# A change to a kernel

A Trainium2 kernel in Tile. Each change is traced through the code before it is run; then its result is given, and at the end why.

## The inputs

From the reference program:

~~~python
D_MODEL = 1024
BATCH = 1
SEQ = 256
DEPTH = 1
EPS = 1e-6
NEG_INF = -1e30
FORCE_SCORE = 1e9
ROPE_THETA = 500000.0
Q_BLOCK = 128
A_HEADS = 8
A_KV_HEADS = 2
A_HEAD_DIM = 64
A_ROPE_DIM = A_HEAD_DIM // 4
CMP_LEN = 32
CMP_STRIDE = 16
CMP_HIDDEN = 256
SLC_LEN = 64
SLC_TOPK = 16
WINDOW = 512
A_WIDTH = A_HEADS * A_HEAD_DIM
A_KV_WIDTH = A_KV_HEADS * A_HEAD_DIM
B_HEADS = 8
Q_LORA = 256
KV_LORA = 128
B_NOPE = 64
B_ROPE = 32
B_V = 64
B_QK = B_NOPE + B_ROPE
B_WIDTH = B_HEADS * B_V
MIX_WIDTH = A_WIDTH + B_WIDTH
IN_SIZES = (A_WIDTH, A_KV_WIDTH, A_KV_WIDTH, A_KV_WIDTH, A_KV_WIDTH, A_KV_WIDTH, A_KV_WIDTH,
            3 * A_HEADS, Q_LORA, KV_LORA, B_ROPE)
IN_WIDTH = sum(IN_SIZES)
P_HEADS = 8
N_KEYS = 128
N_EXPERTS = N_KEYS * N_KEYS
P_KEY_DIM = 256
P_TOPK = 16
P_CHUNK = 128
kernel_name = 'hybrid_nsa_mla_peer_layer'
~~~

The reference program's inputs, by name, type and shape:

~~~text
x: float32 [1, 256, 1024]
positions: int32 [1, 256]
norm1_gain: float32 [1, 1024]
w_in: float32 [1, 1024, 1720]
nsa_q_gain: float32 [1, 64]
nsa_kc_gain: float32 [1, 64]
nsa_ks_gain: float32 [1, 64]
nsa_kw_gain: float32 [1, 64]
cmp_pos: float32 [1, 32, 64]
cmp_k_w1: float32 [1, 2048, 256]
cmp_k_w2: float32 [1, 256, 64]
cmp_v_w1: float32 [1, 2048, 256]
cmp_v_w2: float32 [1, 256, 64]
mla_q_lora_gain: float32 [1, 256]
mla_w_uq: float32 [1, 256, 768]
mla_kv_lora_gain: float32 [1, 128]
mla_w_ukv: float32 [1, 128, 1024]
mla_q_gain: float32 [1, 96]
mla_k_gain: float32 [1, 96]
out_gain_a: float32 [1, 512]
out_gain_b: float32 [1, 512]
w_out: float32 [1, 1024, 1024]
norm2_gain: float32 [1, 1024]
peer_w_q: float32 [1, 1024, 2048]
peer_sub_keys: float32 [1, 8, 2, 128, 128]
peer_u: float32 [1, 16384, 1024]
peer_v: float32 [1, 16384, 1024]
~~~

## The kernel

This version passes the check below. Parts that the changes do not touch are left out, as marked.

~~~python
import numpy as np
import concourse.bacc as _bacc
import concourse.bass as bass
import concourse.tile as tile
from concourse import mybir
from concourse.bass_utils import run_bass_kernel_spmd
F32 = mybir.dt.float32
F32R = mybir.dt.float32r
F16 = mybir.dt.float16
BF16 = mybir.dt.bfloat16
I32 = mybir.dt.int32
U32 = mybir.dt.uint32
# ... lines 13 to 36 left out
P_G2 = 8
# ... lines 38 to 60 left out
    for tt in range(2):
# ... lines 62 to 72 left out
def body(tc, nc, ap, dbg=None):
    V, A, T, G, S = nc.vector, nc.scalar, nc.tensor, nc.gpsimd, nc.sync
# ... lines 75 to 78 left out
    with ExitStack() as ctx:
        pool = lambda name, bufs, **k: ctx.enter_context(tc.tile_pool(name=name, bufs=bufs, **k))
        cst = pool("cst", 1)
# ... lines 82 to 87 left out
        def slot(i, name, dt=F32):
            return big.tile([128, 4096], dt, tag="b%d" % i, name=name)
# ... lines 90 to 102 left out
        def bank(name, tag="ps"):
            return ps.tile([128, 512], F32, tag=tag, name=name, bufs=4 if tag == "ps" else 2)
        def accum(name):
            return acc.tile([128, 512], F32, tag="acc", name=name)
        nraw = [0]
        def raw(name, mixed=False):
            nraw[0] += 1
            t = "raw" if not mixed else ("raw", "lo", "lo", "raw", "lo", "raw", "lo")[nraw[0] % 7]
            return (rawp if t == "raw" else ring).tile([128, 1024], F32, tag=t, name=name)
        def small(shape, name, dt=F32, bufs=None):
            return sm.tile(shape, dt, tag=name, name=name, bufs=bufs or 2)
# ... lines 114 to 117 left out
        def rsqrt(out, ss, n, p=128, m=1):
            x = small([128, 16], "rs_x")[:p, :m]
            V.tensor_scalar(x, ss, 1.0 / n, EPS, op0=ALU.mult, op1=ALU.add)
            G.tensor_tensor(out, x, mhalf[:p, :m], op=ALU.pow)
        mhalf = cst.tile([128, 16], F32, name="mhalf")
        G.memset(mhalf, -0.5)
        fe = slot(0, "fe")
        r_tsf = Ring(fe[:, 0:1024], 512, 2)
        r_rt1 = Ring(fe[:, 1024:1536], 256, 2)
        r_rt2 = Ring(fe[:, 1536:2048], 256, 2)
        r_sq = Ring(fe[:, 2048:3072], 512, 2)
        r_pc = Ring(fe[:, 3072:3328], 128, 2)
        r_cqn = Ring(fe[:, 3328:4096], 384, 2)
        xx = slot(1, "xx")
# ... lines 132 to 134 left out
        con = cst.tile([128, C_N], F32, name="con")
        ident = con[:, C_ID:C_ID + 128]
        one = con[:, C_ONE:C_ONE + 1]
        pp = cst.tile([128, P_N], F32, name="pp")
        posi = cst.tile([128, 3], I32, name="posi")
        iot = cst.tile([128, 128, 4], F16, name="iot")
        posf = cst.tile([128, 3], F32, name="posf")
        xnT = cst.tile([128, 8, 2, 256], F32R, name="xnT", tag="xT")
        wsm = slot(5, "wsm")
# ... lines 144 to 150 left out
        cm = slot(6, "cm")
# ... lines 152 to 154 left out
        hg = cm[:, 3072:3328].rearrange("p (v f n) -> p v f n", v=2, f=2)
# ... lines 156 to 163 left out
        scrB = slot(7, "scrB")
# ... lines 165 to 170 left out
        misc = cst.tile([128, 120], F32, name="misc")
# ... lines 172 to 175 left out
        qkB = slot(4, "qkB")
# ... lines 177 to 181 left out
        vB = ring.tile([128, 1024], F32, tag="hi", name="vB").rearrange("p (t n) -> p t n", t=2)
        PT = [ring.tile([128, 1024], F32, tag="hi", name="PT") for k in range(2)]
        r_PT = Ring2([t[:, q * 512:(q + 1) * 512] for t in PT for q in range(2)])
        tsls = [slice(tt * 128, (tt + 1) * 128) for tt in range(2)]
        offs = np.cumsum([0] + [8 * g for g in WIN_GROUPS])
        class Side:
            def __init__(self, depth):
                self.depth, self.todo, self.live, self.i = depth, [], [], 0
            def add(self, *units):
                self.todo += units
            def step(self, n=1):
                for _ in range(n):
                    if self.i >= len(self.live):
                        self.i = 0
                        if self.todo and len(self.live) < self.depth:
                            self.live.append(self.todo.pop(0))
                    if not self.live:
                        return
                    if next(self.live[self.i], "end") == "end":
                        self.live.pop(self.i)
                    else:
# ... lines 203 to 208 stand in the diff
        def load_pack(src, w, name):
            r = [raw(name, True)[:, :4 * w] for q in range(2)]
            for q in range(2):
                S.dma_start(out=r[q], in_=src[:, q * 4 * w:(q + 1) * 4 * w])
            return r
        def split_pack(r, i, w, name):
# ... lines 215 to 232 stand in the diff
            for kk in range(2):
                b = bank("tx")
                for k in range(4):
                    c = kk * 4 + k
                    T.transpose(b[:, k * 128:(k + 1) * 128], src[:, c * 128:(c + 1) * 128], ident)
                yield
                f = ring_f().rearrange("p (k n) -> p k n", k=4)
                fs.append(f)
                V.tensor_tensor(f, b.rearrange("p (k n) -> p k n", k=4),
                                pp[:, gain_col + kk * 4:gain_col + kk * 4 + 4, None].broadcast_to((128, 4, 128)), op=ALU.mult)
                A.activation(out=dst[:, kk * 4:kk * 4 + 4, 0, tt * 128:(tt + 1) * 128], in_=f, func=AF.Copy)
                yield
            for kk in range(2):
                V.tensor_tensor(dst[:, kk * 4:kk * 4 + 4, 1, tt * 128:(tt + 1) * 128], fs[kk],
                                dst[:, kk * 4:kk * 4 + 4, 0, tt * 128:(tt + 1) * 128].bitcast(F32), op=ALU.subtract)
        def mm_pack(o, tt, w, xT=xnT):
            hi, lo = w
            for n, (q, ww) in enumerate(((0, hi), (1, hi), (0, lo))):
                for k in range(8):
                    T.matmul(o, lhsT=xT[:, k, q, tsls[tt]], rhs=ww[:, k, :], start=(n == 0 and k == 0), stop=(n == 2 and k == 7))
                yield
# ... lines 254 to 256 left out
        def do(gen):
            for _ in gen:
                pass
        cosf, sinf, nsin = rope[:, 2, :], rope[:, 3, :], rope[:, 0, :]
        def rotate(X, H, half, col, step, p=128, dst=None):
            cv = cosf[:p, col * 16:(col + 1) * 16:step][:, None, None, :].broadcast_to((p, H, 2, half))
            sv = sinf[:p, col * 16:(col + 1) * 16:step][:, None, :].broadcast_to((p, H, half))
            nv = nsin[:p, col * 16:(col + 1) * 16:step][:, None, :].broadcast_to((p, H, half))
            t1 = r_rt1(H * 2 * half)[:p].rearrange("p (h a f) -> p h a f", h=H, a=2)
            t2 = r_rt2(H * 2 * half)[:p].rearrange("p (h a f) -> p h a f", h=H, a=2)
# ... lines 267 to 271 left out
            V.tensor_tensor(D, t1, t2, op=ALU.add)
        def rope_tables():
# ... lines 274 to 278 left out
            V.tensor_scalar(kf, kf, MAGIC, None, op0=ALU.add)
            V.tensor_scalar(kf, kf, MAGIC, None, op0=ALU.subtract)
            c1 = 6.28125
            c2 = float(np.float32(round((TWO_PI - c1) * 2 ** 20) / 2 ** 20))
            c3 = float(np.float32(TWO_PI - c1 - c2))
            for c in (c1, c2, c3):
                V.scalar_tensor_tensor(ang, kf, -c, ang, op0=ALU.mult, op1=ALU.add)
            V.tensor_scalar(ang, ang, PI_DOWN, -PI_DOWN, op0=ALU.min, op1=ALU.max)
            A.activation(out=sinf, in_=ang, func=AF.Sin)
            V.scalar_tensor_tensor(kf, ang, -1.0, ang, op0=ALU.mult, op1=ALU.max)
            V.tensor_scalar(kf, kf, -1.0, TWO_PI / 4, op0=ALU.mult, op1=ALU.add)
            A.activation(out=cosf, in_=kf, func=AF.Sin)
            V.tensor_scalar(nsin, sinf, -1.0, None, op0=ALU.mult)
        def low_post(tt, b):
            sq = r_sq()
            ss = small([128, 2], "l_ss")
            A.activation(out=sq[:, 0:256], in_=b[:, 0:256], func=AF.Square, accum_out=ss[:, 0:1])
            A.activation(out=sq[:, 256:384], in_=b[:, 256:384], func=AF.Square, accum_out=ss[:, 1:2])
            A.activation(out=sq[:, 384:416], in_=b[:, 384:416], func=AF.Square, accum_out=krss[:, tt:tt + 1])
            A.activation(out=gate[:, tt, :], in_=b[:, 416:440], func=AF.Exp, scale=-1.0)
            V.tensor_scalar(ss[:, 1:2], ss[:, 1:2], 2.0, None, op0=ALU.mult)
            rr = small([128, 2], "l_rr")
            rsqrt(rr, ss, 256.0, 128, 2)
            krg = small([128, 32], "krg")
            V.tensor_tensor(krg, b[:, 384:416], gBK[:, 64:96], op=ALU.mult)
            rotate(krg[:, None, :], 1, 16, tt, 1, dst=rkr[:, tt, None, :])
            V.tensor_scalar(cqn[tt][:, 0:256], b[:, 0:256], rr[:, 0:1], None, op0=ALU.mult)
            V.tensor_scalar(cqn[tt][:, 256:384], b[:, 256:384], rr[:, 1:2], None, op0=ALU.mult)
            V.tensor_scalar(gate[:, tt, :], gate[:, tt, :], 1.0, None, op0=ALU.add)
            V.reciprocal(gate[:, tt, :], gate[:, tt, :])
        kv6 = cm[:, 0:1024].rearrange("p (v g n c l) -> p v g n c l", v=2, g=2, n=16, c=8)
        def kv_T(w):
            b = bank("kvT")
            for v in range(2):
                for n, (q, ww) in enumerate(((0, w[0]), (1, w[0]), (0, w[1]))):
                    for k in range(8):
                        T.matmul(b[:, v * 256:(v + 1) * 256], lhsT=ww[:, k, v * 128:(v + 1) * 128], rhs=xnT[:, k, q, :],
# ... lines 316 to 318 left out
            for g in range(2):
                A.activation(out=kT2[0:64, :, g, :], in_=bv[g * 64:(g + 1) * 64, :, :], func=AF.Copy)
# ... lines 321 to 337 left out
        def b_proj(tt):
            tsl = tsls[tt]
            ssq = small([128, 16], "b_ss")
            rb = small([128, 16], "b_rs")
            bk = bank("bk")
            T.matmul(bk, lhsT=ckvT[:, tsl], rhs=wukv[:, 0:512], start=True, stop=True)
            sqk = r_sq()
            A.activation(out=sqk, in_=bk, func=AF.Square)
            bq = []
            for i in range(2):
                b = bank("bq%d" % i)
# ... lines 349 to 351 left out
                A.activation(out=sqb[:, i * 384:(i + 1) * 384], in_=b[:, :384], func=AF.Square)
            V.tensor_reduce(out=ssq[:, 8:16], in_=sqk.rearrange("p (h d) -> p h d", h=8), axis=AX.X, op=ALU.add)
            V.tensor_scalar(ssq[:, 8:16], ssq[:, 8:16], krss[:, tt:tt + 1], None, op0=ALU.add)
            yield
            bvv = bank("bv")
            T.matmul(bvv, lhsT=ckvT[:, tsl], rhs=wukv[:, 512:1024], start=True, stop=True)
            A.activation(out=vB[:, tt, :], in_=bvv, func=AF.Copy)
            V.tensor_reduce(out=ssq[:, 0:8], in_=sqb.rearrange("p (h d) -> p h d", h=8), axis=AX.X, op=ALU.add)
# ... lines 360 to 362 left out
            G.tensor_tensor(kn[:, :, 64:96], rkr[:, tt, None, :].broadcast_to((128, 8, 32)), rb[:, 8:16, None].broadcast_to((128, 8, 32)), op=ALU.mult)
            G.tensor_tensor(kn[:, :, 0:64], kn[:, :, 0:64], gBK[:, None, 0:64].broadcast_to((128, 8, 64)), op=ALU.mult)
# ... lines 365 to 370 left out
        def b_qkT(tt):
            for src, dst in ((kn, kTb), (qn, qTb)):
                for i in range(2):
                    bt = bank("bT")
                    for h in range(4):
                        T.transpose(bt[:96, h * 128:(h + 1) * 128], src[:, i * 4 + h, :], ident)
                    A.activation(out=dst[:96, i * 4:(i + 1) * 4, tsls[tt]], in_=bt[:96, :].rearrange("p (h t) -> p h t", h=4), func=AF.Copy)
                    yield
        def a_norm(tt, b, lo, hi):
            n = hi - lo
            qa = qas[tt][:, lo:hi, :]
            bv = b[:, :n * 64].rearrange("p (h d) -> p h d", h=n)
            ssq = small([128, 8], "a_ss")[:, :n]
            rb = small([128, 8], "a_rs")[:, :n]
            sq = r_sq()[:, :n * 64]
            A.activation(out=sq, in_=b[:, :n * 64], func=AF.Square)
            V.tensor_reduce(out=ssq, in_=sq.rearrange("p (h d) -> p h d", h=n), axis=AX.X, op=ALU.add)
            if n == 4:
                A.activation(out=vA[:, tt, :], in_=b[:, 256:512], func=AF.Copy)
            rsqrt(rb, ssq, 64.0, 128, n)
            yield
            V.tensor_tensor(qa, bv, rb[:, :, None].broadcast_to((128, n, 64)), op=ALU.mult)
            V.tensor_tensor(qa, qa, gA[:, lo:hi, :], op=ALU.mult)
            rotate(qa[:, :, 0:16], n, 8, tt, 2)
            yield
        def a_qT(tt):
            bt = bank("aT")
            for r in range(4):
                T.transpose(bt[:, r * 128:(r + 1) * 128], qas[tt][:, 2 * r:2 * r + 2, :], ident)
            A.activation(out=qTa[:, :, tsls[tt]], in_=bt.rearrange("p (r t) -> p r t", r=4), func=AF.Copy)
            yield
        def a_kT(tt):
            bt = bank("aT2")
            for r in range(2):
                T.transpose(bt[:, r * 128:(r + 1) * 128], qas[tt][:, 8 + 2 * r:10 + 2 * r, :], ident)
            A.activation(out=kTa[:, :, tsls[tt]], in_=bt[:, :256].rearrange("p (r t) -> p r t", r=2), func=AF.Copy)
            yield
        w1t = {}
        def load_w1():
            for v in range(2):
                for ch in range(4):
                    t = raw("w1", True)
                    S.dma_start(out=t, in_=ap["w1"][v][:, ch * 1024:(ch + 1) * 1024])
                    w1t[v, ch] = t.rearrange("p (c m) -> p c m", c=4)
        def hidden(v):
            b = bank("hid", "lg")
            for c in range(16):
                q = slice((c % 4) * 32, (c % 4 + 1) * 32)
                T.matmul(b[q, 0:256], lhsT=blk[:, v, c, :, :], rhs=w1t[v, c // 4][:, c % 4, :], start=(c < 4), stop=(c >= 12))
                if c % 4 == 3:
                    yield
            hs_ = r_sq()[:, 0:256]
            A.activation(out=hs_, in_=b[:, 0:256], func=AF.Copy)
            yield
            bt = bank("hidT")[:, 0:256]
            for half in range(2):
                T.transpose(bt[:, half * 128:(half + 1) * 128], hs_[:, half * 128:(half + 1) * 128], ident)
            for half in range(2):
                V.tensor_reduce(out=hg[:, v, half, :].rearrange("p (g n) -> p g n", g=2)[:, :, 0:16],
# ... lines 430 to 436 stand in the diff
                for half in range(2):
                    T.matmul(b2[:64, v * 64:(v + 1) * 64], lhsT=hg[:, v, half, :], rhs=w2[:, v, half, :], start=(half == 0), stop=(half == 1))
            ssc = small([64, 1], "c_ss")
            rsc = small([64, 1], "c_rs")
            A.activation(out=kc, in_=b2[:64, 0:64], func=AF.Square, accum_out=ssc)
            A.activation(out=vc, in_=b2[:64, 64:128], func=AF.Copy)
            rsqrt(rsc, ssc, 64.0, 64, 1)
            yield
            V.scalar_tensor_tensor(kc, b2[:64, 0:64], rsc, gKC[:64, :], op0=ALU.mult, op1=ALU.mult)
            rotate(kc[:, None, 0:16], 1, 8, 2, 2, p=64)
            for g in range(2):
                V.tensor_copy(Z[g * 32:(g + 1) * 32, g * 64:(g + 1) * 64], kc[g * 32:(g + 1) * 32, :])
            yield
            b3 = bank("kcT")
            T.transpose(b3[:, 0:64], Z, ident[:64, :64])
            T.matmul(b3[:, 64:128], lhsT=con[:64, C_SEL:C_SEL + 128], rhs=vc, start=True, stop=True)
            V.tensor_copy(kcT, b3[:, 0:64])
            V.tensor_tensor(VCb, b3[:, 64:128][:, None, :].broadcast_to((128, 8, 64)),
                            con[:, C_BLK:C_BLK + 8, None].broadcast_to((128, 8, 64)), op=ALU.mult)
            yield
        ev = [0]
        def evac(dst, src):
            ev[0] = (ev[0] + 1) % 3
            if ev[0] == 0:
                V.tensor_copy(dst, src)
            else:
                A.activation(out=dst, in_=src, func=AF.Copy)
        def finish(o, tt, ab):
            ov = o.rearrange("p (c t) -> p c t", c=4)
            s2 = r_sq().rearrange("p (c t) -> p c t", c=4)
            f = r_tsf().rearrange("p (c t) -> p c t", c=4)
            V.tensor_tensor(f, ov, pp[:, P_OG + ab * 4:P_OG + ab * 4 + 4, None].broadcast_to((128, 4, 128)), op=ALU.mult)
            h = mixT[:, ab * 4:ab * 4 + 4, 0, tsls[tt]]
            A.activation(out=h, in_=f, func=AF.Copy)
            V.tensor_tensor(mixT[:, ab * 4:ab * 4 + 4, 1, tsls[tt]], f, h.bitcast(F32), op=ALU.subtract)
            A.activation(out=s2, in_=ov, func=AF.Square)
            yield
            b = bank("o_ss")
            for c in range(4):
                T.matmul(b[:, 0:1], lhsT=s2[:, c, :], rhs=one, start=(c == 0), stop=(c == 3))
            rsqrt(ro[:, tt, ab:ab + 1], b[:, 0:1], 512.0, 128, 1)
            yield
        def unit_B(tt, hp, o):
            nk = 128 * (tt + 1)
            hb = 512 // nk
            nkc = tt + 1
            h0 = hp * hb
            b = bank("sB")
            bs = b.rearrange("p (h n) -> p h n", h=hb)
            for hh in range(hb):
                T.matmul(bs[:, hh, :], lhsT=qTb[:96, h0 + hh, tsls[tt]], rhs=kTb[:96, h0 + hh, :nk], start=(hh == 0), stop=False)
            T.matmul(bs[:, :, nk - 128:nk], lhsT=idb, rhs=trim[:, None, :].broadcast_to((128, hb, 128)), start=False, stop=True)
            nm = small([128, 4], "nmB", bufs=6)
            su = small([128, 4], "suB", bufs=6)
            V.tensor_reduce(out=nm[:, :hb], in_=bs, axis=AX.X, op=ALU.max, negate=True)
            yield
            P = r_P().rearrange("p (h n) -> p h n", h=hb)
            for hh in range(hb):
                A.activation(out=P[:, hh, :], in_=bs[:, hh, :], func=AF.Exp, bias=nm[:, hh:hh + 1], accum_out=su[:, hh:hh + 1])
            yield
            V.reciprocal(su[:, :hb], su[:, :hb])
            for hh in range(hb):
                V.tensor_scalar(P[:, hh, :], P[:, hh, :], su[:, hh:hh + 1], None, op0=ALU.mult)
            yield
            bt = bank("pTB")
            btv = bt.rearrange("p (h c q) -> p h c q", h=hb, c=nkc)
            for hh in range(hb):
                for c in range(nkc):
                    T.transpose(btv[:, hh, c, :], P[:, hh, c * 128:(c + 1) * 128], ident)
            pt = r_PT()
            evac(pt, bt)
            yield
            ptv = pt.rearrange("p (h c q) -> p h c q", h=hb, c=nkc)
            for c in range(nkc):
                for hh in range(hb):
                    h = h0 + hh
                    T.matmul(o[(h % 2) * 64:(h % 2) * 64 + 64, (h // 2) * 128:(h // 2 + 1) * 128],
                             lhsT=vB[:, c, h * 64:(h + 1) * 64], rhs=ptv[:, hh, c, :],
                             start=(h < 2 and c == 0), stop=(h >= 6 and c == nkc - 1))
            yield
            if h0 + hb == 8:
                yield from finish(o, tt, 1)
        held = {}
        def unit_A(tt, rr, g, o):
            nk = 128 * (tt + 1)
            nkc = tt + 1
            n2 = 2 * len(rr)
            gs = slice(g * 64, (g + 1) * 64)
            b = bank("sA")
            bs = b.rearrange("p (r b n) -> p r b n", r=len(rr), b=2)
            for i, r in enumerate(rr):
                T.matmul(bs[:, i], lhsT=qTa[gs, r, tsls[tt]], rhs=kTa[gs, :, :nk], start=(i == 0), stop=False)
# ... lines 529 to 556 left out
            for i, r in enumerate(rr):
# ... lines 558 to 564 left out
            if rr[-1] == 3:
                yield from finish(o, tt, 0)
        def open_A(o):
            T.matmul(o, lhsT=zer[:, 0:128], rhs=zer[:, None, 0:256].broadcast_to((128, 2, 256)), start=True, stop=False)
            yield
        def unit_C(tt, o):
            b = bank("sC")
            for r in range(4):
                T.matmul(b[:, r * 64:(r + 1) * 64], lhsT=qTa[:, r, tsls[tt]], rhs=kcT, start=True, stop=True)
            pc = r_pc().rearrange("p (m n) -> p m n", m=8)
            m8 = small([128, 8], "m8")
            V.tensor_tensor(pc, b[:, 0:256].rearrange("p (m n) -> p m n", m=8)[:, :, 0:16],
                            con[:, C_CMN + tt * 16:C_CMN + tt * 16 + 16][:, None, :].broadcast_to((128, 8, 16)), op=ALU.add)
            V.tensor_reduce(out=m8, in_=pc, axis=AX.X, op=ALU.max)
            V.tensor_tensor(pc, pc, m8[:, :, None].broadcast_to((128, 8, 16)), op=ALU.subtract)
            yield
            A.activation(out=pc, in_=pc, func=AF.Exp)
            yield
            V.tensor_reduce(out=m8, in_=pc, axis=AX.X, op=ALU.add)
            V.reciprocal(m8, m8)
            V.tensor_tensor(m8, m8, gate[:, tt, 0:8], op=ALU.mult)
            V.tensor_tensor(pc, pc, m8[:, :, None].broadcast_to((128, 8, 16)), op=ALU.mult)
            V.tensor_tensor(pc, pc, con[:, C_CM1 + tt * 16:C_CM1 + tt * 16 + 16][:, None, :].broadcast_to((128, 8, 16)), op=ALU.mult)
            yield
            bt = bank("pTC")
            T.transpose(bt[:, 0:128], pc, ident)
            pcT = cm[:, 512 + tt * 128:640 + tt * 128]
            V.tensor_copy(pcT, bt[:, 0:128])
            yield
            for r in range(4):
                T.matmul(o[:, r * 128:(r + 1) * 128], lhsT=VCb[:, 2 * r:2 * r + 2, :], rhs=pcT, start=False, stop=False)
            yield
        h = x
        hs = nc.dram_tensor("hs", (256, 1024), F32, kind="Internal").ap()
        with tc.manual_schedule():
# ... lines 600 to 602 left out
            win = {}
            def load_win(gi):
                win[gi] = load_pack(ap["win"][:, offs[gi]:offs[gi + 1]], WIN_GROUPS[gi], "win")
            def split_win(gi, halves=(0, 1)):
                if 0 in halves:
                    win[gi] = split_pack(win[gi], (2, 3)[gi % 2], WIN_GROUPS[gi], "win%d" % gi)
                for q in halves:
                    win[gi][1](q)
            G.memset(posi, 0)
            G.memset(cm[:, 2048:3328], 0.0)
# ... lines 613 to 628 left out
            A.activation(out=misc[:, 118:119], in_=mhalf[:, 0:1], func=AF.Square)
            ss1 = small([128, 2], "n_ss")
            rs1 = small([128, 2], "n_rs")
            for tt in range(2):
                A.activation(out=xs[:, tt, :], in_=x[:, tt, :], func=AF.Square, accum_out=ss1[:, tt:tt + 1])
                rsqrt(rs1[:, tt:tt + 1], ss1[:, tt:tt + 1], 1024.0, 128, 1)
                V.tensor_scalar(xs[:, tt, :], x[:, tt, :], rs1[:, tt:tt + 1], None, op0=ALU.mult)
            G.memset(Z, 0.0)
            G.memset(zer, 0.0)
            tx = [transposed_split(xs[:, tt, :], P_G1, xnT, tt, (r_tsf, Ring(scrB[:, 0:1024], 512, 2))[tt]) for tt in range(2)]
            win[0] = split_pack(win[0], 2, 256, "win0")
            next(tx[0])
            win[0][1](0, G)
# ... lines 642 to 654 stand in the diff
            V.tensor_scalar(gA[:, 0:8, :], gA[:, 0:8, :], 0.125, None, op0=ALU.mult)
            V.tensor_scalar(gB[:, 64:160], gB[:, 64:160], float(np.float32(96 ** -0.5)), None, op0=ALU.mult)
            V.tensor_copy(trim, con[:, C_TRI:C_TRI + 128])
            V.tensor_copy(idb, ident)
            V.tensor_copy(iot, con[:, C_IOTA:C_IOTA + 128, None].broadcast_to((128, 128, 4)))
            cqn = [r_cqn(), r_cqn()]
            lows = [accum("low"), accum("low")]
            for tt in range(2):
                do(mm_pack(lows[tt][:, 0:256], tt, win[0][0]))
            load_win(3)
            split_win(2)
            for tt in range(2):
                do(mm_pack(lows[tt][:, 256:440], tt, win[1][0]))
# ... lines 668 to 670 left out
            kv = kv_T(win[2][0])
            next(kv), next(kv), next(kv)
            b_T(0)
            do(kv)
# ... lines 675 to 679 left out
            aq = [accum("aq"), accum("aq")]
            next(bp[0])
            do(mm_pack(aq[0][:, 0:256], 0, win[3][0]))
            next(bp[0])
            next(bl)
            do(mm_pack(aq[1][:, 0:256], 1, win[3][0]))
            load_win(6)
            split_win(5)
            next(bp[0])
            do(mm_pack(aq[0][:, 256:512], 0, win[4][0]))
            next(bp[1])
            next(bp[1])
            do(mm_pack(aq[1][:, 256:512], 1, win[4][0]))
            do(b_qkT(0))
            load_w1()
            split_win(6)
            next(bp[1])
            an = [a_norm(tt, aq[tt], 0, 8) for tt in range(2)]
            next(an[0])
# ... lines 699 to 781 stand in the diff
                rs = small([128, 1], "n2_rs")
                V.tensor_reduce(out=ss, in_=s4[tt], axis=AX.X, op=ALU.add)
                rsqrt(rs, ss, 1024.0, 128, 1)
# ... lines 785 to 806 stand in the diff
        big.release()
        bpool = pool("bp", 1, reuse_waits="tile")
        B = bpool.tile([128, 128, 256], F32, name="B")
        Bf = B.rearrange("p j t -> p (j t)")
        qT = Bf[:, 64 * 256:80 * 256].rearrange("p (m t) -> p m t", m=16)
        keys = Bf[:, 80 * 256:88 * 256]
        sqq = Bf[:, 88 * 256:92 * 256]
        tk = Bf[:, 96 * 256:112 * 256]
        sc = Bf[:, 112 * 256:128 * 256].rearrange("p (t m n) -> p t m n", t=2, m=16)
        cand = tk[:, 0:2048].rearrange("p (h a b) -> p h a b", h=8, a=16)
# ... lines 817 to 826 left out
        rq = cst.tile([128, 16], F32, name="rq")
        idx = cst.tile([128, 2, 256], F16, name="idx")
        gf = cst.tile([128, 2, 256], F16, name="gf")
        S.dma_start(out=keys, in_=ap["keys"])
        state = {"done": 0, "routed": 0, "scores": 0}
        NQ, NU = 16, 128
        N = NQ + 2 * NU
        raws, parts, pend = {}, {}, {}
        def load(s):
            if s >= N:
                return
            r = raw("raw")
            if s < NQ:
                src = ap["wq"][:, s * 1024:(s + 1) * 1024]
            elif s < NQ + NU:
                src = ap["u"][s - NQ]
            else:
                src = ap["v"][:, (s - NQ - NU) * 1024:(s - NQ - NU + 1) * 1024]
            S.dma_start(out=r, in_=src)
            raws[s] = r
        def split(s):
            if s >= N:
                return
            src = raws.pop(s)
            hi = ring.tile([128, 1024], F32R, tag="hi", name="hi")
            lo = ring.tile([128, 1024], F32R, tag="lo", name="lo")
            A.activation(out=hi, in_=src, func=AF.Copy)
            e = G if (s < NQ + NU and s % 2) else V
            e.tensor_tensor(lo, src, hi.bitcast(F32), op=ALU.subtract)
            parts[s] = (hi, lo)
# ... lines 857 to 859 left out
        def wsplit(j):
            w = ring.tile([128, 2, 256], F32R, tag="w", name="w", bufs=2)
            A.activation(out=w[:, 0, :], in_=B[:, j, :], func=AF.Copy)
            V.tensor_tensor(w[:, 1, :], B[:, j, :], w[:, 0, :].bitcast(F32), op=ALU.subtract)
            wparts[j] = w
        def xproj(out, s):
            hi, lo = parts.pop(s)
            hv = hi.rearrange("p (k m) -> p k m", k=8)
            lv = lo.rearrange("p (k m) -> p k m", k=8)
            for q in range(2):
                for k in range(8):
                    T.matmul(out, lhsT=hv[:, k, :], rhs=xtT[:, k, q, :], start=(k == 0 and q == 0), stop=False)
            for k in range(8):
                T.matmul(out, lhsT=lv[:, k, :], rhs=xtT[:, k, 0, :], start=False, stop=(k == 7))
        def topk_steps(tt):
            for m in range(16):
                while m >= state["scores"]:
# ... lines 877 to 889 left out
            for q in range(2):
                hs_ = slice(q * 4, q * 4 + 4)
                V.tensor_tensor(cand[:, hs_], tv[:, hs_, 0, :, None].broadcast_to((128, 4, 16, 16)), tv[:, hs_, 1, None, :].broadcast_to((128, 4, 16, 16)), op=ALU.add)
# ... lines 893 to 988 left out
        with tc.manual_schedule():
# ... lines 990 to 996 left out
            for s in range(NQ):
# ... lines 998 to 1011 left out
                def scores(m2=m2, sqv=sqv):
                    for tt in range(2):
                        T.matmul(bss[:, tt * 8 + m2:tt * 8 + m2 + 1], lhsT=sqv[:, tt * 128:(tt + 1) * 128], rhs=one, start=True, stop=True)
                    bs = bank("s")
# ... lines 1016 to 1020 left out
                    A.activation(out=sc[:, :, 2 * m2:2 * m2 + 2, :], in_=bs.rearrange("p (t m n) -> p t m n", t=2, m=2), func=AF.Copy)
# ... lines 1022 to 1025 left out
            for s in range(NQ, NQ + NU):
# ... lines 1027 to 1029 left out
                if s % 2 == 0:
                    b = bank("a")
                xproj(b[:, (s % 2) * 256:(s % 2) * 256 + 256], s)
                if j == 126:
                    for _ in work:
# ... lines 1035 to 1040 left out
                if s % 2:
# ... lines 1042 to 1044 left out
                    if td < 256:
                        A.activation(out=dst[:, :, td:], in_=bv[:, :, td:], func=AF.Gelu_apprx_tanh)
                    if td > 0:
                        if j < 127:
                            a = ring.tile([128, 2, 256], F32, tag="w", name="gl", bufs=2)
                        else:
                            a = raw("gl")[:, 0:512].rearrange("p (j t) -> p j t", j=2)
                        A.activation(out=a[:, :, :td], in_=bv[:, :, :td], func=AF.Gelu_apprx_tanh)
# ... lines 1053 to 1056 left out
            ya = [[bank("y") for n in range(2)] for tt in range(2)]
            for s in range(NQ + NU, N):
# ... lines 1059 to 1063 left out
                (hi, lo), wh = parts.pop(s), wparts.pop(j)
                for tt in range(2):
                    tsl = slice(tt * 128, (tt + 1) * 128)
                    for q, src in ((0, hi), (0, lo), (1, hi)):
                        for n in range(2):
                            T.matmul(ya[tt][n], lhsT=wh[:, q, tsl], rhs=src[:, n * 512:(n + 1) * 512],
                                     start=(j == 0 and q == 0 and src is hi), stop=(j == 127 and q == 1))
        hr = [raw("hr") for tt in range(2)]
        for tt in range(2):
            S.dma_start(out=hr[tt], in_=hs[tt * 128:(tt + 1) * 128, :])
        for tt in range(2):
            for n in range(2):
                hv = hr[tt][:, n * 512:(n + 1) * 512]
                V.scalar_tensor_tensor(hv, ya[tt][n], 1.0 / GSCALE, hv, op0=ALU.mult, op1=ALU.add)
                S.dma_start(out=ap["out"][tt * 128:(tt + 1) * 128, n * 512:(n + 1) * 512], in_=hv)
IN_SIZES = (512, 128, 128, 128, 128, 128, 128, 24, 256, 128, 32)
def layout(x, positions, norm1_gain, w_in,
# ... lines 1081 to 1085 left out
    n = np.asarray
    off = np.cumsum((0,) + IN_SIZES)
# ... lines 1088 to 1093 left out
    w = n(w_in)[0].reshape(8, 128, -1)
    win = np.concatenate([w[:, :, g].transpose(1, 0, 2).reshape(128, -1) for g in groups], axis=1)
    col = lambda v, k: n(v)[0].reshape(k, 128).T
    oga = n(out_gain_a)[0].reshape(2, 4, 64).transpose(0, 2, 1).reshape(128, 4)
    pp = np.concatenate([col(norm1_gain, 8), col(norm2_gain, 8), oga, col(out_gain_b, 4),
                         col(mla_q_lora_gain, 2), col(mla_kv_lora_gain, 1),
                         n(cmp_pos)[0].reshape(16, 128).T], axis=1)
    rows = np.concatenate([n(v)[0] for v in (nsa_q_gain, nsa_ks_gain, nsa_kw_gain, nsa_kc_gain, mla_q_gain, mla_k_gain)])[None, :]
    wukv = n(mla_w_ukv)[0].reshape(128, 8, 2, 64).transpose(0, 2, 1, 3).reshape(128, 1024)
    wu = np.concatenate([n(mla_w_uq)[0].reshape(2, 128, 768).transpose(1, 0, 2).reshape(128, 1536), wukv], axis=1)
    w1 = np.stack([n(m)[0].reshape(16, 128, 256).transpose(1, 0, 2).reshape(128, 4096) for m in (cmp_k_w1, cmp_v_w1)])
    w2 = np.stack([n(m)[0].reshape(2, 128, 64).transpose(1, 0, 2) for m in (cmp_k_w2, cmp_v_w2)], axis=1).reshape(128, 256)
# ... lines 1106 to 1112 stand in the diff
    v = n(peer_v)[0].reshape(128, 131072)
    d = dict(x=n(x)[0], pos=n(positions), con=_constants(), pp=pp, rows=rows, win=win, wu=wu, w1=w1, w2=w2,
             wout=wout, wq=wq, keys=keys, u=u, v=v)
    return {k: np.ascontiguousarray(a) for k, a in d.items()}
def kernel(x, positions, norm1_gain, w_in,
           nsa_q_gain, nsa_kc_gain, nsa_ks_gain, nsa_kw_gain,
           cmp_pos, cmp_k_w1, cmp_k_w2, cmp_v_w1, cmp_v_w2,
           mla_q_lora_gain, mla_w_uq, mla_kv_lora_gain, mla_w_ukv, mla_q_gain, mla_k_gain,
           out_gain_a, out_gain_b, w_out,
           norm2_gain, peer_w_q, peer_sub_keys, peer_u, peer_v):
    arrays = layout(x, positions, norm1_gain, w_in,
# ... lines 1124 to 1134 left out
    return np.asarray(r.results[0]["out"]).reshape(1, 256, 1024)
~~~

## The check

Each version is built for the chip and then run in the instruction-level simulator with its race detector on. The run must end, and the outputs must be finite and agree with the reference within bounds. A version can fail by a data race, a semaphore race, a deadlock, NaN or inf, wrong values, a read of memory that it has not written, or a refusal by the build. The simulator fills memory that was never written with NaN and refuses most reads of bytes that still belong to an earlier tile. Tile gives a tile its slot at its first write; tiles of one tag take their slots in the order in which the code first writes them, while other ready work may be reordered; a deadlock over slots is found when the kernel is built. The race detector takes semaphore waits and drains, with what follows from them, as order. Queue order serves between TensorE's matmuls and transposes, except in the row-tile case below; on another engine it does not order a compute instruction's write after an earlier compute instruction's read, whatever the distance. It also counts as data races, when nothing orders them, two engines on one PSUM bank and 32-partition quadrant, reads included; two matmuls from different row tiles of one tiling mode into one bank and quadrant; and two Pool instructions in which different Q7 cores both read or both write the same 16 partitions, the cores being counted from each operand's start partition. A wait on an engine's compute instruction covers its earlier compute instructions. Most reads of SBUF or PSUM bytes last written under another tensor's name are refused, padding included.

## Change 1, to the kernel above

~~~diff
--- before.py
+++ after.py
@@ -203,6 +203,9 @@
                         self.i += 1
             def has(self, u):
                 return u in self.todo or u in self.live
+            def until(self, u):
+                while self.has(u):
+                    self.step()
             def drain(self):
                 while self.todo or self.live:
                     self.step()
@@ -215,18 +218,25 @@
             d = slot(i, name, F32R)
             hi, lo = d[:, :8 * w], d[:, 2048:2048 + 8 * w]
             out = (hi.rearrange("p (k n) -> p k n", k=8), lo.rearrange("p (k n) -> p k n", k=8))
-            def half(q, e=None, lo_now=True, hi_now=True):
+            def part(q, e=None, what="hl"):
+                cs = slice(q * 2 * w, (q + 1) * 2 * w)
+                src = r[q // 2][:, (q % 2) * 2 * w:(q % 2 + 1) * 2 * w]
+                if "h" in what:
+                    A.activation(out=hi[:, cs], in_=src, func=AF.Copy)
+                if "l" in what:
+                    (e or G).tensor_tensor(lo[:, cs], src, hi[:, cs].bitcast(F32), op=ALU.subtract)
+            def half(q, e=None, what="hl"):
                 cs = slice(q * 4 * w, (q + 1) * 4 * w)
-                if hi_now:
+                if "h" in what:
                     A.activation(out=hi[:, cs], in_=r[q], func=AF.Copy)
-                if not lo_now:
+                if "l" not in what:
                     return
                 if (e or (V, G)[q]) is V:
                     V.tensor_tensor(lo[:, cs], r[q], hi[:, cs].bitcast(F32), op=ALU.subtract)
                 else:
-                    for u in range(2):
-                        us = slice(cs.start + u * 2 * w, cs.start + (u + 1) * 2 * w)
-                        G.tensor_tensor(lo[:, us], r[q][:, u * 2 * w:(u + 1) * 2 * w], hi[:, us].bitcast(F32), op=ALU.subtract)
+                    part(2 * q, G, "l")
+                    part(2 * q + 1, G, "l")
+            half.part = part
             return out, half
         def transposed_split(src, gain_col, dst, tt, ring_f):
             fs = []
@@ -430,7 +440,16 @@
                                 in_=bt[:, half * 128:(half + 1) * 128].rearrange("p (c g n) -> p g n c", c=4, g=2), axis=AX.X, op=ALU.add)
             yield
         def compress_out():
-            A.activation(out=hg, in_=hg, func=AF.Gelu_apprx_tanh)
+            t = r_sq()[:, 0:256].rearrange("p (v f n) -> p v f n", v=2, f=2)
+            A.activation(out=t, in_=hg, func=AF.Square)
+            V.tensor_scalar(t, t, 0.044715, 1.0, op0=ALU.mult, op1=ALU.add)
+            V.tensor_tensor(t, t, hg, op=ALU.mult)
+            V.tensor_scalar(t, t, -2.0 * (2.0 / np.pi) ** 0.5, 80.0, op0=ALU.mult, op1=ALU.min)
+            yield
+            A.activation(out=t, in_=t, func=AF.Exp)
+            V.tensor_scalar(t, t, 1.0, None, op0=ALU.add)
+            V.reciprocal(t, t)
+            V.tensor_tensor(hg, hg, t, op=ALU.mult)
             yield
             b2 = bank("cmp2")
             for v in range(2):
@@ -642,13 +661,13 @@
             next(tx[0])
             next(tx[0])
             next(tx[0])
-            win[0][1](1, lo_now=False)
+            win[0][1](1, None, "h")
             next(tx[1])
             next(tx[1])
             next(tx[1])
             next(tx[1])
             do(tx[0])
-            win[0][1](1, V, hi_now=False)
+            win[0][1](1, V, "l")
             do(tx[1])
             split_win(1)
             rope_tables()
@@ -699,83 +718,29 @@
             next(an[1])
             do(bl)
             side = Side(6)
-            ak = [bank("ak", "lg"), bank("ak", "lg")]
-            do(mm_pack(ak[0][:, 0:256], 0, win[5][0]))
-            do(an[0])
-            do(mm_pack(ak[1][:, 0:256], 1, win[5][0]))
-            do(b_qkT(1))
-            do(an[1])
-            mixT = slot(3, "mix", F32R).rearrange("p (c s t) -> p c s t", c=8, s=2)
-            oB = [accum("oB"), accum("oB")]
-            side.add(*[unit_B(tt, hp, oB[1 - tt]) for tt in (1, 0) for hp in range(4 if tt else 2)])
-            for tt in range(2):
-                for _ in mm_pack(ak[tt][:, 256:512], tt, win[6][0]):
-                    side.step(2)
-                do(a_norm(tt, ak[tt], 8, 12))
             wos = {}
             wo_slot = (2, 7, 4, 6)
+            hx = [raw("hx") for tt in range(2)]
+            s4 = [small([128, 4], "n2_s4") for tt in range(2)]
             def load_wo(n):
                 wos[n] = load_pack(ap["wout"][:, n * 2048:(n + 1) * 2048], 256, "wo")
             def split_wo(n):
                 wos[n] = split_pack(wos[n], wo_slot[n], 256, "wo%d" % n)
-            hid = hidden(0)
-            for i, _ in enumerate(hid):
-                if i in (1, 2):
-                    do(a_qT(i - 1))
-                if i in (4, 5):
-                    do(a_kT(i - 4))
-                side.step(2)
-            load_wo(0)
-            hid = hidden(1)
-            for i, _ in enumerate(hid):
-                side.step(2)
-            load_wo(1)
-            def flow(n):
-                for _ in range(n):
-                    side.step()
-                    tick[0] += 1
-                    if tick[0] % 4 == 0:
-                        next(wo_parts, None)
-            def wo_all():
-                for n in range(3):
-                    split_wo(n)
-                    for q in range(2):
-                        wos[n][1](q)
-                        yield
-                    if n < 2:
-                        load_wo(n + 2)
-            tick = [0]
-            wo_parts = wo_all()
-            oA = [accum("oA"), accum("oA")]
-            side.add(open_A(oA[0]))
-            ua = [unit_A(1, (r,), g, oA[0]) for r in range(4) for g in range(2)]
-            side.add(*ua[:4])
-            co = compress_out()
-            next(co)
-            for i in range(3):
-                side.step(8)
-                next(co)
-            side.add(unit_C(1, oA[0]))
-            side.add(*ua[4:])
-            side.add(open_A(oA[1]), unit_C(0, oA[1]))
-            side.add(*[unit_A(0, rr, g, oA[1]) for rr in ((0, 1), (2, 3)) for g in range(2)])
-            while side.has(ua[-1]):
-                flow(1)
-            xtT = cst.tile([128, 8, 2, 256], F32R, name="xtT", tag="xT")
+                for q in range(4):
+                    wos[n][1].part(q)
+                    yield
             def wo_mm(tt, n, ab):
                 o = bank("wo", "lg")[:, 0:256]
-                hi, lo = wos[n][0]
+                hi, lo = wos[(1 - ab) * 2 + n // 2][0]
                 for m, (q, ww) in enumerate(((0, hi), (1, hi), (0, lo))):
                     for c in range(4):
-                        cc = ab * 4 + c
-                        T.matmul(o, lhsT=mixT[:, cc, q, tsls[tt]], rhs=ww[:, cc, :], start=(m == 0 and c == 0), stop=(m == 2 and c == 3))
+                        T.matmul(o, lhsT=mixT[:, ab * 4 + c, q, tsls[tt]], rhs=ww[:, (n % 2) * 4 + c, :],
+                                 start=(m == 0 and c == 0), stop=(m == 2 and c == 3))
                     yield
                 hv = h[:, tt, n * 256:(n + 1) * 256]
                 V.scalar_tensor_tensor(hv, o, ro[:, tt, ab:ab + 1], hv, op0=ALU.mult, op1=ALU.add)
                 if ab == 0:
                     A.activation(out=hx[tt][:, n * 256:(n + 1) * 256], in_=hv, func=AF.Square, accum_out=s4[tt][:, n:n + 1])
-            hx = [raw("hx") for tt in range(2)]
-            s4 = [small([128, 4], "n2_s4") for tt in range(2)]
             def norm2(tt):
                 S.dma_start(out=hs[tt * 128:(tt + 1) * 128, :], in_=h[:, tt, :])
                 ss = small([128, 1], "n2_ss")
@@ -785,22 +750,74 @@
                 for q in range(4):
                     qs = slice(q * 256, (q + 1) * 256)
                     V.tensor_scalar(hx[tt][:, qs], h[:, tt, qs], rs, None, op0=ALU.mult)
+            def beside(gen, n):
+                for _ in gen:
+                    side.step(n)
+            oB = [accum("oB"), accum("oB")]
+            ub = [unit_B(tt, hp, oB[tt]) for tt in (0, 1) for hp in range(4 if tt else 2)]
+            ak = [bank("ak", "lg"), bank("ak", "lg")]
+            side.add(*ub[:2])
+            beside(mm_pack(ak[0][:, 0:256], 0, win[5][0]), 1)
+            do(an[0])
+            beside(mm_pack(ak[1][:, 0:256], 1, win[5][0]), 1)
+            mixT = slot(3, "mix", F32R).rearrange("p (c s t) -> p c s t", c=8, s=2)
+            beside(b_qkT(1), 1)
+            do(an[1])
+            side.add(*ub[2:])
+            for tt in range(2):
+                beside(mm_pack(ak[tt][:, 256:512], tt, win[6][0]), 2)
+                do(a_norm(tt, ak[tt], 8, 12))
+            beside(hidden(0), 1)
+            do(a_qT(0))
+            side.step(2)
+            do(a_qT(1))
+            load_wo(0)
+            beside(hidden(1), 1)
+            do(a_kT(0))
+            side.step(2)
+            do(a_kT(1))
+            load_wo(1)
+            oA = [accum("oA"), accum("oA")]
+            ua = [unit_A(1, (r,), g, oA[1]) for r in range(4) for g in range(2)]
+            side.add(open_A(oA[1]), *ua[:4])
+            beside(split_wo(0), 2)
+            load_wo(2)
+            co = compress_out()
+            for i in range(5):
+                next(co)
+                side.step(3)
+            side.add(unit_C(1, oA[1]), *ua[4:])
+            side.add(open_A(oA[0]), unit_C(0, oA[0]))
+            side.add(*[unit_A(0, rr, g, oA[0]) for rr in ((0, 1), (2, 3)) for g in range(2)])
+            beside(split_wo(1), 1)
+            load_wo(3)
+            side.until(ub[-1])
+            w2g, w3g = split_wo(2), split_wo(3)
             for n in range(4):
-                for ab in (1, 0):
-                    for _ in wo_mm(1, n, ab):
-                        side.step(2)
-                if n == 0:
-                    split_wo(3)
+                for tt in range(2):
+                    beside(wo_mm(tt, n, 1), 2)
+                    if n < 2:
+                        next(w2g)
+            side.until(ua[-1])
+            for n in range(4):
                 if n < 2:
-                    wos[3][1](n)
+                    next(w3g)
+                beside(wo_mm(1, n, 0), 2)
+                if n < 2:
+                    next(w3g)
+            side.drain()
+            xtT = cst.tile([128, 8, 2, 256], F32R, name="xtT", tag="xT")
             norm2(1)
-            for n in range(4):
-                for _ in wo_mm(0, n, 1):
-                    side.step(2)
-            side.drain()
-            do(transposed_split(hx[1], P_G2, xtT, 1, r_tsf))
-            for n in range(4):
-                do(wo_mm(0, n, 0))
+            do(wo_mm(0, 0, 0))
+            tx = transposed_split(hx[1], P_G2, xtT, 1, r_tsf)
+            next(tx)
+            next(tx)
+            do(wo_mm(0, 1, 0))
+            next(tx)
+            next(tx)
+            do(wo_mm(0, 2, 0))
+            do(wo_mm(0, 3, 0))
+            do(tx)
             norm2(0)
             do(transposed_split(hx[0], P_G2, xtT, 0, r_tsf))
         tap("h", h)
@@ -1106,7 +1123,7 @@
     wo = n(w_out)[0]
     woa = wo[:512].reshape(2, 4, 64, 1024).transpose(1, 0, 2, 3).reshape(4, 128, 1024)
     wo = np.concatenate([woa, wo[512:].reshape(4, 128, 1024)], axis=0)
-    wout = wo.reshape(8, 128, 4, 256).transpose(1, 2, 0, 3).reshape(128, 8192)
+    wout = wo.reshape(2, 4, 128, 4, 256)[::-1].transpose(2, 0, 3, 1, 4).reshape(128, 8192)
     wq = n(peer_w_q)[0].reshape(8, 128, 16, 128).transpose(1, 2, 0, 3).reshape(128, 16384)
     keys = n(peer_sub_keys)[0].reshape(16, 128, 128).transpose(2, 0, 1).reshape(128, 2048)
     u = n(peer_u)[0].reshape(128, 128, 8, 128).transpose(1, 3, 2, 0).reshape(128, 128, 1024)
~~~

### Trace

1. Hunks in order.
 - `Side.until`: host-side loop only.
 - `split_pack`: `part(q, e, what)` works on quarters of 2w columns; `half` takes `what`; `half.part` is exported.
 - `compress_out`: the Gelu becomes Square, four Vector ops, Exp and three Vector ops on `t` from `r_sq`, with one more yield.
 - `win[0][1]` calls: renamed flags.
 - Main section: `hx` and `s4` are made earlier; `split_wo` is a generator; `wo_mm` indexes `wos[(1 - ab) * 2 + n // 2]`; the B units start at tt 0; oA/oB are indexed by tt; `flow` and `wo_all` are gone. Tags touched include b2, b3, b4, b6, b7, acc, ps, lg, raw, xT.
 - Tail: `transposed_split` is interleaved with `wo_mm(0, …)`.
 - `layout`: `wout` is permuted.

2. `part` arithmetic, w=256: q=3 gives `cs` 1536:2048 and `src = r[1][:, 512:1024]`. `r[1]` holds packed columns 1024:2048, so they agree. `half(1)` with G calls parts 2 and 3, half(0, G) parts 0 and 1. `half(1, None, "h")` writes hi and returns; `half(1, V, "l")` takes the V branch. The same bytes as before are covered.

3. Does the weight layout match? `wo.reshape(2,4,128,4,256)[::-1].transpose(2,0,3,1,4)` has flat index ((abr*4+n)*4+c)*256+col, with abr=1-ab. Pack number is abr*2+n//2, and k inside the pack is (n%2)*4+c. `wo_mm` reads exactly `wos[(1 - ab) * 2 + n // 2]` and `(n % 2) * 4 + c`. For ab=0, n=3 this is pack 3, k 4 to 7. It matches.

4. Generator counts. `split_wo` yields four times. `w2g` is advanced for n=0,1 and two tt: four. `w3g` is advanced twice for each of n=0,1: four, so pack 3 is whole before n=2 reads it. Pack 2 is whole before ab=0 starts. `compress_out` now yields five times, and `for i in range(5)` makes five `next(co)` calls. The tail gives `tx` four nexts for four yields, and `do(tx)` runs the lo writes.

5. Gelu formula: t = x²·0.044715+1, times x, times -2√(2/π), capped at 80, so e^80 is about 5.5e34 and finite; hg/(1+e^t) equals the tanh form. `hg` is 256 columns (2·2·64), as is `t`. Padding columns were zeroed by `G.memset(cm[:, 2048:3328], 0.0)` and give 0·0.5=0. All operands are SBUF fp32 and legal.

6. Can `t` be overwritten across the yield? `r_sq` has two places, so two other calls are needed. Between the first and second `next(co)` stand three side steps. Of the printed unit code only `finish` calls `r_sq`, and the only B finish that could still be open is `ub[5]`; A finishes sit at the end of A units not yet added. At most one call; `t` survives.

7. Does `finish` run before `mixT` exists? Side steps: 1 and 2 go to u0, 3 to u1, then u0, u1, u0 (step 6). `mixT` is bound there. During `b_qkT(1)` steps 7 to 10 are u1 s3, u0 s5, u1 s4, u0 end. Step 11 is u1 s5, step 12 is u1 s6, the finish. `mixT` was bound earlier, and win[5] in b3 has been read by both `mm_pack` calls by then. Its s2 is read at step 14; no `a_norm` falls between 12 and 14, so the ring keeps it.

8. acc slots (the buffer count is in a left-out line; two is the count that fits ps 4 + lg 2 + acc in eight banks). `oB[0]` is first written at step 8, after `do(an[0])` has finished with `aq[0]`. `oB[1]` is first written by ub[2], added after `do(an[1])`. `open_A(oA[1])` comes when u1's finish (step 14) is over. `open_A(oA[0])` queues behind ua[7], well behind ub[5]. First writes go in release order, so no cycle.

9. Data readiness for tt=0 units: qTb/kTb from `do(b_qkT(0))`, nk=128 only; vB for c=0 from `b_proj(0)`; `trim` and `idb` are written earlier. ub[2:] are added after `beside(b_qkT(1), 1)` ends. ua are added after both `a_kT` calls, and `unit_C(1)` after all five `next(co)`. `wo_mm(tt, n, 1)` follows `side.until(ub[-1])`; ub[1] finished long before, so mixT and `ro` columns for ab=1 stand. ab=0, tt=1 follows `until(ua[-1])`, and tt=0 follows `side.drain()`.

10. Big slots. b2: win[6] was last read by the ak projections before `split_wo(0)`. b4 (qkB): `until(ub[-1])` precedes `w2g`. b7 (scrB): its map is left out; the earlier code also wrote pack 1 there while A units ran.

11. b6 (cm): `w3g` writes hi on ACT right after `until(ua[-1])`. Might unit_C(0), which reads `pcT` and `VCb`, still be running? C0 is queued two places after ua[7], so it joins about two rounds later and issues its last cm read on its fifth step, near R+6. ua[7] carries score, softmax, transpose and output steps plus two finish yields, ending near R+7. About 113 side steps precede in total. The margin is thin, and A's body is partly left out; a C0 left with only its last matmul would need nothing further from ACT. Old code allowed a further dozen steps here.

12. ps banks: units join one per round, so about one holds a score bank across a round; cmp2 adds one. Transposes release in their own step. Four suffice. lg: `ak` pair freed by `a_norm` before `hid`, then one or two `wo`.

13. raw tags: two early `hx` calls shift `nraw`, so load tags rotate, but slots go at first write. `hx[1]` is first written while at most pack 3's raws are unsplit; w1 already used several raw buffers. xtT is first written after xnT's last reader.

14. Weighing: indices, counts and orders all close on printed lines. The riskiest access is the b6 write; against unit_C(0) the queue position behind ua[7], with its two finish yields, closes it by a narrow count. If it failed, it would be a slot deadlock. Forecast: it passes.

Verdict before the run: it passes the check (chance of passing: 74 in 100).

### Result

The version passed the check.

## Why change 1 passed

A near version produced NaN or inf:

~~~text
NonfiniteError: dt.float32@fe_78_set+2048:[[4096, 128], [1, 256]]_acted has 1 nonfinite elements, 0.0030517578125%
~~~

From that version to this one:

~~~diff
--- before.py
+++ after.py
@@ -445,6 +445,7 @@
             V.tensor_scalar(t, t, 0.044715, 1.0, op0=ALU.mult, op1=ALU.add)
             V.tensor_tensor(t, t, hg, op=ALU.mult)
-            yield
-            A.activation(out=t, in_=t, func=AF.Exp, scale=-2.0 * (2.0 / np.pi) ** 0.5)
+            V.tensor_scalar(t, t, -2.0 * (2.0 / np.pi) ** 0.5, 80.0, op0=ALU.mult, op1=ALU.min)
+            yield
+            A.activation(out=t, in_=t, func=AF.Exp)
             V.tensor_scalar(t, t, 1.0, None, op0=ALU.add)
             V.reciprocal(t, t)
~~~

The change replaces a built-in Gelu with a hand-made sigmoid form, and the easiest place to break is the new Exp. It receives -2√(2/π)·(x + 0.044715x³), which grows with the cube of a negative x. By arithmetic the fp32 Exp overflows above about 88.7, which x near -10.1 already reaches. The line that keeps it right is `V.tensor_scalar(t, t, -2.0 * (2.0 / np.pi) ** 0.5, 80.0, op0=ALU.mult, op1=ALU.min)`. It caps the argument at 80, so Exp gives at most about 5.5e34. The reciprocal is then finite and `hg` times it is practically 0, as the tanh form would give.

The near version put the factor into `scale=` of the Exp and had no cap. Its message names an `_acted` tensor at `fe` +2048 with 256 columns: the first place of `r_sq = Ring(fe[:, 2048:3072], 512, 2)`, where `t` lies. One element of 128·256 = 32768 is 0.00305%, so exactly one overflowed. The differing lines leave no other candidate, though the message names no instruction. The deciding rule comes from the check and the message: an inf on the way fails, even where `reciprocal` would likely have turned it into 0. A chip result for that version was not run. The parent kernel used `Gelu_apprx_tanh` there and had no such Exp.

The trace in hindsight. Step 5 decided the case: it read "capped at 80, so e^80 is about 5.5e34 and finite", the very line the near version lacks. Step 14 nonetheless ranked the b6 write as the riskiest access.

Step 1 is false in "four Vector ops, Exp": three stand before the Exp (`tensor_scalar`, `tensor_tensor`, `tensor_scalar`) and three after it.

Steps 6 and 11 rested partly on the left-out part of `unit_A`, step 8 on the unprinted acc buffer count, step 10 on the unprinted scrB map, and step 13 on raw buffer counts not printed. The pass settles the b6 slot doubt of step 11 for the build, since a slot deadlock is found there.

To carry over. When a built-in activation is rewritten through Exp and a reciprocal, work out the largest Exp argument the inputs can give and look for a clamp before the Exp, because this check refuses an inf even where the final product would be finite.
